# A change to a kernel

A Trainium2 kernel in Tile for eight cores. Each change is traced through the code before it is run; then its result is given, and at the end why.

## The inputs

From the reference program:

~~~python
D_MODEL = 1024
BATCH = 1
SEQ = 256
DEPTH = 2
GRID_W = 64
CTX_LEN = 256
BLOCK = 128
WINDOW = 128
ROPE_THETA = 10000.0
A_HQ = 8
A_HKV = 2
A_HD = 64
B_H = 4
B_HD = 64
B_VD = 2 * B_HD
C_HQ = 8
C_HKV = 2
C_HD = 128
N_EXPERTS = 16
N_GROUPS = 4
EXPERTS_PER_GROUP = N_EXPERTS // N_GROUPS
TOP_K = 2
D_EXPERT = 512
N_EVEN = (DEPTH + 1) // 2
N_ODD = DEPTH // 2
ALPHA = (2 * DEPTH) ** 0.25
BETA = (8 * DEPTH) ** -0.25
LN_EPS = 1e-5
QK_EPS = 1e-6
SUBLN_EPS = 1e-5
EVEN_SPLITS = (A_HQ * A_HD, A_HKV * A_HD, A_HKV * A_HD, B_H * 2 * B_HD, B_H * 2 * B_HD, B_H * B_VD)
EVEN_IN = sum(EVEN_SPLITS)
EVEN_OUT = A_HQ * A_HD + B_H * B_VD
ODD_SPLITS = (C_HQ * C_HD, C_HKV * C_HD, C_HKV * C_HD)
ODD_IN = sum(ODD_SPLITS)
ODD_OUT = C_HQ * C_HD
kernel_name = 'hybrid_diffusion_window_diff_axial_moe'
_drawn_inputs = setup_float32
def setup_float32(seed: int = 0) -> dict:
    key = jax.random.key(0)
    ks = jax.random.split(key, 25)
    def nrm(k, shape, s):
        return jax.random.normal(k, shape, jnp.float32) * s
    return {
        'x': nrm(ks[0], (BATCH, SEQ, D_MODEL), 1.0),
        'c': nrm(ks[1], (BATCH, D_MODEL), 1.0),
        'ctx': nrm(ks[2], (BATCH, CTX_LEN, D_MODEL), 1.0),
        'c_ctx': nrm(ks[3], (D_MODEL,), 1.0),
        'w_mod': nrm(ks[4], (DEPTH, D_MODEL, 6 * D_MODEL), 0.5 * D_MODEL ** -0.5),
        'b_mod': nrm(ks[5], (DEPTH, 6 * D_MODEL), 0.02),
        'ln_g': 1.0 + nrm(ks[6], (DEPTH, 2, D_MODEL), 0.02),
        'ln_b': nrm(ks[7], (DEPTH, 2, D_MODEL), 0.02),
        'w_in_even': nrm(ks[8], (N_EVEN, D_MODEL, EVEN_IN), D_MODEL ** -0.5),
        'w_out_even': nrm(ks[9], (N_EVEN, EVEN_OUT, D_MODEL), BETA * EVEN_OUT ** -0.5),
        'sink_logits': nrm(ks[10], (N_EVEN, A_HQ), 0.5),
        'lam_q1': nrm(ks[11], (N_EVEN, B_HD), 0.1),
        'lam_k1': nrm(ks[12], (N_EVEN, B_HD), 0.1),
        'lam_q2': nrm(ks[13], (N_EVEN, B_HD), 0.1),
        'lam_k2': nrm(ks[14], (N_EVEN, B_HD), 0.1),
        'subln_g': 1.0 + nrm(ks[15], (N_EVEN, B_VD), 0.02),
        'w_in_odd': nrm(ks[16], (N_ODD, D_MODEL, ODD_IN), D_MODEL ** -0.5),
        'w_out_odd': nrm(ks[17], (N_ODD, ODD_OUT, D_MODEL), BETA * ODD_OUT ** -0.5),
        'q_norm_g': 1.0 + nrm(ks[18], (N_ODD, C_HD), 0.02),
        'k_norm_g': 1.0 + nrm(ks[19], (N_ODD, C_HD), 0.02),
        'w_router': nrm(ks[20], (D_MODEL, N_EXPERTS), D_MODEL ** -0.5),
        'b_router': nrm(ks[21], (N_EXPERTS,), 0.01),
        'w_gate': nrm(ks[22], (DEPTH, N_EXPERTS, D_MODEL, D_EXPERT), D_MODEL ** -0.5),
        'w_up': nrm(ks[23], (DEPTH, N_EXPERTS, D_MODEL, D_EXPERT), D_MODEL ** -0.5),
        'w_down': nrm(ks[24], (DEPTH, N_EXPERTS, D_EXPERT, D_MODEL), BETA * D_EXPERT ** -0.5),
    }
def setup_float32(seed=0):
    import zlib
    import numpy as np
    out = dict(_drawn_inputs(seed))
    spreads = {}
    factors = {'b_mod': 3.574,
     'sink_logits': 200.0,
     'lam_q1': 5.094,
     'lam_k1': 8.0,
     'lam_q2': 8.0,
     'lam_k2': 8.0,
     'subln_g': 27.693,
     'q_norm_g': 76.123,
     'k_norm_g': 79.739,
     'b_router': 3.593}
    for name, (base, spread) in spreads.items():
        noise = np.random.default_rng([zlib.crc32(name.encode()), seed]).standard_normal(out[name].shape)
        drawn = base * np.exp(spread * noise) if base else spread * noise
        out[name] = jnp.asarray(drawn.astype(out[name].dtype))
    for name, factor in factors.items():
        out[name] = (out[name] * factor).astype(out[name].dtype)
    return out
def setup_inputs():
    return {k: jnp.asarray(v).astype(jnp.bfloat16) for k, v in setup_float32(0).items()}
~~~

## The kernel

This version passes the check below. Parts that the changes do not touch are left out, as marked.

~~~python
import contextlib
import numpy as np
import ml_dtypes
import concourse.bass as bass
from concourse import mybir
BF = mybir.dt.bfloat16
F32 = mybir.dt.float32
ACT = mybir.ActivationFunctionType
ALU = mybir.AluOpType
AX = mybir.AxisListType
GROUPS = [list(range(8))]
ALPHA = 4.0 ** 0.25
# ... lines 13 to 29 left out
def kernel(tc, ins, outs):
# ... lines 31 to 35 left out
    m0 = np.where(i[None, :] <= i[:, None], 0.0, -1e30)
# ... lines 37 to 73 left out
    mm = nc.tensor.matmul
    V, S, G = nc.vector, nc.scalar, nc.gpsimd
    def dep(frm, to):
        tc.add_manual_dep(
            frm.ins,
            to.ins.name,
            mybir.DependencyInfo(mybir.DependencyClass.Sync, mybir.DependencyReason.DATA),
            reason="pacing",
        )
# ... lines 83 to 87 left out
    ):
        def psb(name, tag="mm", bufs=4, dt=F32, shape=(128, 512)):
            return pp.tile(list(shape), dt, name=name, tag=tag, bufs=bufs)
# ... lines 91 to 103 left out
        identb = ap.tile([128, 128], BF, name="identb")
        nc.scalar.dma_start(out=identb[:], in_=c_ident[:, :])
        def rows_tile(name, w, k=1):
            return ap.tile([128, k, w], BF, name=name, tag="rows", bufs=4)
# ... lines 108 to 175 left out
        for c in range(2):
            cols = slice(c * 128, (c + 1) * 128)
# ... lines 178 to 184 left out
        with tc.collective(replica_groups=GROUPS, shared_outs=[m0a[:]], sems=1, stream="m0a") as cc:
            inc = cc.remote_dma_broadcast_einops(m0a[:], mod0[:], remote_sem=cc.sems[0], repeat="R p c v -> S p R c v")
            cc.wait_inc(cc.sems[0], inc, acquire=[m0a[:]])
# ... lines 188 to 195 left out
        wr = ap.tile([128, 8, 16], BF, name="wr")
# ... lines 197 to 200 left out
        with tc.issue_after(e1a.ins):
# ... lines 202 to 220 left out
            for h in range(2):
                for b, nm in enumerate(("ln_g", "ln_b")):
                    src = ins[nm][0].rearrange("l (h c) -> h l c", h=2)[h]
                    gdma(out=lnr[h * 64 : h * 64 + 64, b], in_=src.unsqueeze(0).to_broadcast([64, 2, 512]))
            gdma(out=pair[:], in_=c_pair[:, :, :])
        def mod_rowform(out_, w, boff, m, n):
            hs = range(128 // m)
# ... lines 228 to 236 left out
        def warm(rhs, n, tag="pv", bufs=1):
            pw = psb("pw", tag, bufs)
            w_ = rhs.shape[-1]
# ... lines 240 to 244 left out
        hT = [ap.tile([128, 4, 512], BF, name=f"hT{h}", tag="hT", bufs=4) for h in range(2)]
        def x_T(v):
            for kp in range(4):
                pt = psb("ptx", *(("tr", 2) if kp % 4 > 1 else ("mm", 4)), BF)
                for kk in range(2):
                    k = 2 * kp + kk
                    for t in range(2):
                        c = 2 * kk + t
                        nc.tensor.transpose(pt[:, c * 128 : (c + 1) * 128], xall[v][t][:, 0, k * 128 : (k + 1) * 128], identb[:])
                for kk in range(2):
                    k = 2 * kp + kk
                    o, n_ = hT[k // 4][:, k % 4, v * 256 : (v + 1) * 256], pt[:, kk * 256 : kk * 256 + 256]
                    if kk == 0 or kp == 1:
                        V.tensor_scalar(o, n_, sc1p[:, k, v : v + 1], m0f[:, k, v : v + 1], ALU.mult, ALU.add)
                    else:
                        S.activation(o, n_, ACT.Identity, bias=m0f[:, k, v : v + 1], scale=sc1p[:, k, v : v + 1])
# ... lines 261 to 272 left out
        def proj0_v(t, tag="pv", bufs=1):
            pv = psb("pv", tag, bufs, shape=(128, 192))
            tok = slice(t * 128, (t + 1) * 128)
            for k in range(8):
                mm(pv[:], hT[k // 4][:, k % 4, tok], wv[:, k, :], start=(k == 0), stop=(k == 7))
            S.copy(vrow[:, t, :], pv[:])
        def proj0_mm(t):
            pq = psb("pq", shape=(128, 384))
            tok = slice(t * 128, (t + 1) * 128)
            for k in range(8):
                mm(pq[:], hT[k // 4][:, k % 4, tok], wqk[:, k, :], start=(k == 0), stop=(k == 7))
# ... lines 284 to 286 left out
            if t < 2:
# ... lines 288 to 291 left out
                V.tensor_tensor(ra[:], z3, cb, ALU.mult)
# ... lines 293 to 295 left out
                for xx in range(2):
                    sb_ = s4[:, :, xx, :].unsqueeze(1).to_broadcast([128, 6, 2, 16])
                    V.tensor_tensor(rb4[:, :, :, xx, :], z4[:, :, :, 1 - xx, :], sb_, ALU.mult)
                V.tensor_tensor(qk[:].rearrange("p (h d) -> p h d", d=64), ra[:], rb[:], ALU.add)
            else:
                S.copy(qk[:], pq[:])
            return qk
        def proj0_T(t, qk):
            tok = slice(t * 128, (t + 1) * 128)
            pt = psb("ptq", "tr", 2, BF)
            for g in range(3):
                nc.tensor.transpose(pt[:, g * 128 : (g + 1) * 128], qk[:, g * 128 : (g + 1) * 128], identb[:])
            V.tensor_copy(qkT[:, :, tok], pt[:, 0:384].rearrange("p (g t) -> p g t", g=3))
            V.tensor_copy(akT0[:, tok], pt[64:128, 0:128])
        def small(name, n=1):
            return ap.tile([128, n], F32, name=name, tag=name, bufs=4)
        def softmax(ps, n, scale, name, sink=None, nsink=None):
            nm = small("nm")
            V.tensor_reduce(nm[:], ps[:, :n], AX.X, ALU.max, negate=True)
            if nsink is None:
                V.tensor_scalar(nm[:], nm[:], scale, None, ALU.mult)
            else:
                V.tensor_scalar(nm[:], nm[:], scale, nsink, ALU.mult, ALU.min)
            p = ap.tile([128, 512], BF, name=name, tag="p", bufs=6)
            s = small("ssum")
            S.activation(p[:, :n], ps[:, :n], ACT.Exp, bias=nm[:], scale=scale, accum_out=s[:])
            if sink is not None:
                es = small("es")
                S.activation(es[:], sink, ACT.Exp, bias=nm[:], scale=1.0)
                V.tensor_tensor(s[:], s[:], es[:], ALU.add)
            return p, s
        def transpose_p(p, n, eng):
            pt = psb("ptp", "tr", 2, BF)
            for c in range(n // 128):
                nc.tensor.transpose(pt[:, c * 128 : (c + 1) * 128], p[:, c * 128 : (c + 1) * 128], identb[:])
            def out_(eng):
                pT = ap.tile([128, 4, 128], BF, name="pT", tag="pT", bufs=4)
                eng(pT[:, 0 : n // 128, :], pt[:, :n].rearrange("p (c q) -> p c q", q=128))
                return pT
# ... lines 335 to 345 left out
        V.tensor_scalar(nsinkf[:], sk[:], -1.0, None, ALU.mult)
        lamp = ap.tile([128, 2, 64], F32, name="lamp")
        l4 = lamt[:].rearrange("p (a b) d -> p a b d", b=2)
        V.tensor_tensor(lamp[:], l4[:, :, 0, :], l4[:, :, 1, :], ALU.mult)
        lamd = ap.tile([128, 2], F32, name="lamd")
        V.tensor_reduce(lamd[:], lamp[:], AX.X, ALU.add)
        S.activation(lamd[:], lamd[:], ACT.Exp)
# ... lines 353 to 357 left out
        V.tensor_scalar(subg[:], subr[:], 1.0 - lam_init, None, ALU.mult)
# ... lines 359 to 369 left out
        pmr = psb("pmr", "sm", 1, shape=(128, 256))
        pmr_steps = mod_rowform(pmr, lambda h, k: wm0b[:, k, h, :], 256, 64, 256)
        def keys(t):
            return slice(t * 128, (t + 1) * 128), (0, 512) if t < 2 else (256, 256)
        def qk_b(t, m, out_):
            tok, (k0, n) = keys(t)
            mm(out_, qkT[m * 64 : m * 64 + 64, 1, tok], qkT[m * 64 : m * 64 + 64, 2, k0 : k0 + n], start=True, stop=True)
        def qk_a(t, out_):
            tok, (k0, n) = keys(t)
            mm(out_, qkT[0:64, 0, tok], akT0[:, k0 : k0 + n], start=True, stop=(t >= 2), skip_group_check=True)
            if t < 2:
                kt = 1 - t
                mm(out_[:, kt * 128 : (kt + 1) * 128], identb[:], maskt[:, t, :], start=False, stop=True, skip_group_check=True)
        class Pair:
            def __init__(self, name, n, sink):
                self.n, self.sink = n, sink
                self.nm, self.s = small("nm", 2), small("ssum", 2)
                self.p = [ap.tile([128, 512], BF, name=name, tag="p", bufs=6) for _ in range(2)]
            def top(self, ps, c0, c):
                nm = self.nm[:, c0 : c0 + c]
                V.tensor_reduce(nm, ps, AX.X, ALU.max, negate=True)
                if self.sink:
                    V.tensor_scalar(nm, nm, 0.125, nsinkf[:], ALU.mult, ALU.min)
                else:
                    V.tensor_scalar(nm, nm, 0.125, None, ALU.mult)
            def exp(self, ps, c):
                S.activation(
                    self.p[c][:, : self.n], ps, ACT.Exp, bias=self.nm[:, c : c + 1], scale=0.125, accum_out=self.s[:, c : c + 1]
                )
            def sinks_exp(self):
                self.es = small("es", 2)
                S.activation(self.es[:], self.nm[:], ACT.Exp, bias=sinkf[:], scale=1.0)
# ... lines 402 to 404 left out
            def diff(self):
                cf = small("cf")
                V.reciprocal(cf[:], self.s[:, 1:2])
                V.scalar_tensor_tensor(cf[:], self.s[:, 0:1], nlam[:], cf[:], ALU.mult, ALU.mult)
                self.d1 = ap.tile([128, 128], BF, name="d1", tag="d1", bufs=2)
                V.tensor_scalar(self.d1[:], identb[:], cf[:], None, ALU.mult)
                self.e0 = small("e0")
                V.tensor_tensor(self.e0[:], self.s[:, 0:1], self.s[:, 0:1], ALU.mult)
            def diff_T(self, eng):
                n = self.n
                pt = psb("ptd", "tr", 2, F32)
                for c in range(n // 128):
                    cols = slice(c * 128, (c + 1) * 128)
                    mm(pt[:, cols], self.p[0][:, cols], identb[:], start=True, stop=False)
                    mm(pt[:, cols], self.p[1][:, cols], self.d1[:], start=False, stop=True)
                pT = ap.tile([128, 4, 128], BF, name="pTd", tag="pT", bufs=4)
                eng(pT[:, 0 : n // 128, :], pt[:, :n].rearrange("p (c q) -> p c q", q=128))
                return pT
            def diff_pv(self, qi, pT, k0, tag):
                n = self.n
                po = psb("po", tag, 1, shape=(128, 128))
                for c in range(n // 128):
                    mm(po[:], pT[:, c, :], vrow[:, k0 // 128 + c, 64:192], start=(c == 0), stop=(c == n // 128 - 1))
                sq = ap.tile([128, 128], BF, name="sq", tag="sq", bufs=2)
                ms = small("ms")
                S.activation(sq[:], po[:], ACT.Square, scale=128.0 ** -0.5, accum_out=ms[:])
                self.ms = ms
                return po
            def diff_pow(self):
                e0 = self.e0
                V.scalar_tensor_tensor(e0[:], e0[:], 1e-5, self.ms[:], ALU.mult, ALU.add)
                G.tensor_tensor(e0[:], e0[:], mhalf[:], ALU.pow)
            def diff_out(self, qi, po):
                V.scalar_tensor_tensor(oB[:, qi, :], po[:], self.e0[:], subg[:], ALU.mult, ALU.mult)
        def pv_a(pT, c0, t, out_):
            k0, n = keys(t)[1]
            for c in range(n // 128):
                mm(out_, pT[:, c0 + c, :], vrow[:, k0 // 128 + c, 0:64], start=(c == 0), stop=(c == n // 128 - 1))
        def norm_a(pr, po, t0):
            V.tensor_tensor(oA[:, t0 : t0 + 2, :], po[:], pr.s[:].unsqueeze(2).to_broadcast([128, 2, 64]), ALU.mult)
        xb, xa = Pair("pxb", 512, False), Pair("pxa", 512, True)
        cb_, ca = Pair("pcb", 256, False), Pair("pca", 256, True)
        def scores_a():
            sca = psb("sA2", shape=(128, 2, 256))
# ... lines 449 to 451 left out
        sxb = [psb("sB") for _ in range(2)]
        for m in range(2):
            qk_b(0, m, sxb[m][:])
        sxa = [psb("sA") for _ in range(2)]
        for t in range(2):
            qk_a(t, sxa[t][:])
        scb = [psb("sB2", "pv", 1, shape=(128, 256))]
# ... lines 459 to 462 left out
        proj0_v(3, "tr", 2)
# ... lines 464 to 467 left out
        scb.append(psb("sB2", shape=(128, 256)))
# ... lines 469 to 476 left out
        pTxa = [transpose_p(xa.p[0], 512, S.copy)]
        ca.top(sca[:], 0, 2)
        for _ in pmr_steps:
            pass
        mrow0 = ap.tile([128, 256], F32, name="mrow0", tag="mrow", bufs=1)
        S.copy(mrow0[:], pmr[:])
        with tc.collective(replica_groups=GROUPS, shared_outs=[mr0_[:]], sems=1, stream="m0b") as cc:
            inc = cc.remote_dma_broadcast_einops(mr0_[:], mrow0[:], remote_sem=cc.sems[0], repeat="R p c -> S p R c")
            e1b = cc.last_trigger
            cc.wait_inc(cc.sems[0], inc, acquire=[mr0_[:]])
        pTxa.append(transpose_p(xa.p[1], 512, None))
# ... lines 488 to 492 left out
        poa = psb("poA", shape=(128, 2, 64))
# ... lines 494 to 496 left out
        ptc = psb("ptp", "tr", 2, BF)
        for t in range(2):
            for c in range(2):
                nc.tensor.transpose(ptc[:, (2 * t + c) * 128 : (2 * t + c + 1) * 128], ca.p[t][:, c * 128 : (c + 1) * 128], identb[:])
# ... lines 501 to 504 left out
        pTca = ap.tile([128, 4, 128], BF, name="pTca", tag="pT", bufs=4)
        V.tensor_copy(pTca[:], ptc[:].rearrange("p (c q) -> p c q", q=128))
        cb_.diff_pow()
        poa2 = psb("poA", shape=(128, 2, 64))
# ... lines 509 to 521 left out
        def affine_rows(n, sc, sh, g, b):
            tmp = ap.tile([128, n], F32, name="artmp", tag="aftg", bufs=1)
            G.tensor_scalar(sc, sc, 1.0, None, ALU.add)
            G.tensor_tensor(tmp[:], sc, b, ALU.mult)
            G.tensor_tensor(sh, sh, tmp[:], ALU.add)
            G.tensor_tensor(sc, sc, g, ALU.mult)
# ... lines 528 to 531 left out
        with tc.collective(replica_groups=GROUPS, shared_outs=[gA[:], gB[:]], sems=2) as cc:
            inc = cc.remote_dma_broadcast_einops(gB[:], oB[:], remote_sem=cc.sems[0], rearrange="R (S p) t f -> S (t p) R f")
            inc2 = cc.remote_dma_broadcast_einops(gA[:], oA[:], remote_sem=cc.sems[1], rearrange="R (S p) t f -> S (t p) R f")
            e2 = cc.last_trigger
            cc.wait_inc(cc.sems[0], inc, acquire=[gB[:]])
            cc.wait_inc(cc.sems[1], inc2, acquire=[gA[:]])
        pm1 = psb("pm1", shape=(128, 128))
        for _ in mod_rowform(pm1, lambda h, k: wm1[:, h, k, :], 768, 64, 128):
            pass
        warm(warm_rhs[:], 4, "mm", 4)
        moew = {}
        def load_moe(l):
            wg = [wp.tile([128, 8, 512], BF, name=f"wg{l}{e}", tag="wg", bufs=2) for e in range(2)]
            wu = [wp.tile([128, 8, 512], BF, name=f"wu{l}{e}", tag="wu", bufs=2) for e in range(2)]
            wd = [wp.tile([128, 4, 1024], BF, name=f"wd{l}{e}", tag="wd", bufs=2) for e in range(2)]
            r = []
            for e in range(2):
                for w_, nm in ((wg, "w_gate"), (wu, "w_up")):
                    for h in range(2):
                        r.append(
                            dma(
                                out=w_[e][:, 4 * h : 4 * h + 4, :].rearrange("p (q k) f -> p q k f", q=2),
# ... lines 554 to 556 left out
            for e in range(2):
                r.append(dma(out=wd[e][:], in_=ins["w_down"][l, e].rearrange("(j p) d -> p j d", p=128)))
            moew[l] = (wg, wu, wd)
            return r[0:4], r[4:8], r[8:10]
        ld0 = load_moe(0)
        dep(ld0[0][0], e2)
        for g in range(2, 6):
            load_wm1(g)
        def layer_norm(y, g, res, n, pi, nm):
            t1 = ap.tile([128, n], F32, name="t1" + nm, tag="lt1", bufs=1)
            st = small("lst", 4)
            sq = ap.tile([128, n], BF, name="lsq" + nm, tag="sg", bufs=2)
            mu, me = psb("psm", "pv", 1, shape=(128, 2)), psb("pst", "sm", 1, shape=(128, 1))
            hc = [slice(h * n // 2, (h + 1) * n // 2) for h in range(2)]
            for cols in hc:
                V.tensor_tensor(t1[:, cols], y[:, cols], g[:, cols], ALU.mult)
            for h, cols in enumerate(hc):
                V.scalar_tensor_tensor(t1[:, cols], res[:, cols], ALPHA, t1[:, cols], ALU.mult, ALU.add, accum_out=st[:, h : h + 1])
                S.activation(sq[:, cols], t1[:, cols], ACT.Square, accum_out=st[:, 2 + h : 3 + h])
# ... lines 576 to 579 left out
            V.tensor_scalar(nm2[:], msb[:], msb[:], -1.0, ALU.mult, ALU.mult)
# ... lines 581 to 587 left out
        def affine(dst, xh, gb, eng):
            t1, me, nv = xh
            n = t1.shape[1]
            t2 = ap.tile([128, n], F32, name="t2" + eng.__class__.__name__, tag="aft" + ("v" if eng is V else "g"), bufs=1)
            if eng is V:
                V.scalar_tensor_tensor(t2[:], t1[:], me[:, 0:1], gb[0], ALU.subtract, ALU.mult)
                w = 256
                for cols in (slice(c, c + w) for c in range(0, n, w)):
                    V.scalar_tensor_tensor(dst[:, cols], t2[:, cols], nv[:], gb[1][:, cols], ALU.mult, ALU.add)
            else:
                G.tensor_scalar(t2[:], t1[:], me[:, 0:1], nv[:], ALU.subtract, ALU.mult)
                G.tensor_tensor(t2[:], t2[:], gb[0], ALU.mult)
                G.tensor_tensor(dst, t2[:], gb[1], ALU.add)
        def out_proj(oT, w, m, nsplit, nm):
            n = 1024 // nsplit
            py = psb("py" + nm)
            for i_, k in enumerate((4, 5, 6, 7, 0, 1, 2, 3)):
                for s_ in range(nsplit):
                    mm(
                        py[s_ * m : (s_ + 1) * m, 0:n],
                        oT[:, k, :],
                        w[:, k, s_ * n : (s_ + 1) * n],
                        start=(i_ == 0),
                        stop=(i_ == 7),
                    )
            return py
        QORD = {2: (0, 2, 1, 3), 4: (0, 1, 2, 3)}
        def gather_rows(src, nsplit, nt, nm):
            dst = [rows_tile(nm + str(q), 256, nt) for q in range(4)]
            with tc.collective(replica_groups=GROUPS, shared_outs=[d[:] for d in dst], sems=4) as cc:
                inc = [0] * 4
                for q in QORD[nsplit]:
                    if nsplit == 2:
                        sv = src[q // 2 * 64 : q // 2 * 64 + 64, q % 2 * 256 : q % 2 * 256 + 256]
                    else:
                        sv = src[q * 32 : q * 32 + 32, :]
                    inc[q] = cc.remote_dma_broadcast_einops(
                        dst[q][:], sv, remote_sem=cc.sems[q], repeat="R (t p) c -> S (R p) t c", sizes={"t": nt}
                    )
                sends.append(cc.last_trigger)
                for q in QORD[nsplit]:
# ... lines 629 to 634 stand in the diff
            n = nt * 128
            for i_, k in enumerate(2 * q + kk for q in QORD[8 // nt] for kk in range(2)):
                pt = psb("ptr", "mm", 4, BF)
                h, kk = k // 4, k % 4
                for t in range(nt):
                    src = rows[k // 2][:, t, k % 2 * 128 : k % 2 * 128 + 128] if contiguous else rows[k // 2][:, t, k % 2 :: 2]
                    nc.tensor.transpose(pt[:, t * 128 : (t + 1) * 128], src, identb[:])
                h2T_first.append((S.copy if i_ % 3 == 1 else V.tensor_copy)(hT_[h][:, kk, 0:n], pt[:, 0:n]))
            return hT_
        def ranks(v, a, m, nm2):
# ... lines 645 to 648 left out
            ge = ap.tile(big, F32, name="ge" + nm2, tag="ge", bufs=2)
            gt = ap.tile(big, F32, name="gt" + nm2, tag="gt", bufs=2)
            V.tensor_tensor(ge[:], v1, v0, ALU.is_ge)
            V.tensor_tensor(gt[:], v1, v0, ALU.is_gt)
            V.tensor_tensor(ge[:], ge[:], lt, ALU.mult)
            V.tensor_tensor(ge[:], ge[:], gt[:], ALU.max)
            rk = ap.tile([m, a, 4], F32, name="rk" + nm2)
            V.tensor_reduce(rk[:], ge[:], AX.X, ALU.add)
# ... lines 657 to 673 stand in the diff
            return sc
        def router_gates(sc, nq, nt, nm):
            m = 128 // nq
            V.tensor_scalar(sc[:], sc[:], 1.0, None, ALU.add)
            V.reciprocal(sc[:], sc[:])
            se = ap.tile([m, 4, 4], F32, name="se" + nm)
            V.tensor_tensor(se[:].rearrange("p g e -> p (g e)"), sc[:], brb[0:m, :], ALU.add)
            s6 = ap.tile([m, 4, 6], F32, name="s6" + nm)
# ... lines 682 to 690 left out
            V.scalar_tensor_tensor(
                rk[:], rk[:], 2.0, gk[:].rearrange("p o g -> p (o g)").unsqueeze(2).to_broadcast([m, 4, 4]), ALU.is_lt, ALU.mult
# ... lines 693 to 695 left out
            V.scalar_tensor_tensor(wt[:], rk[:].rearrange("p g e -> p (g e)"), 1.0, sc[:], ALU.mult, ALU.mult, accum_out=dn[:])
            V.reciprocal(dn[:], dn[:])
            gt_ = ap.tile([m, 16], BF, name="gates" + nm)
            V.tensor_scalar(gt_[:], wt[:], dn[:], None, ALU.mult)
            gall = ap.tile([128, nt, 16], BF, name="gall" + nm)
            with tc.collective(replica_groups=GROUPS, shared_outs=[gall[:]], sems=1, stream="g" + nm) as cc:
                inc = cc.remote_dma_broadcast_einops(
                    gall[:], gt_[:], remote_sem=cc.sems[0], repeat="R (t p) e -> S (R p) t e", sizes={"t": nt}
                )
# ... lines 705 to 724 stand in the diff
                        nc.tensor.transpose(ptg[:, t * 128 : (t + 1) * 128], gall[:, t, :], identb[:])
                    gT = ap.tile([16, 512], BF, name="gT" + nm, tag="gT", bufs=1)
                    V.tensor_copy(gT[:, 0:n], ptg[:, 0:n])
                if j in (4, 5):
                    e = j - 4
                    pgb = psb("pgb", "pv", 1)
                    mm(pgb[:, 0:n], selt[:, e, :], gT[:, 0:n], start=True, stop=True)
                    S.copy(gb[:, e, 0:n], pgb[:, 0:n])
                for jj in {4: range(2), 5: (2, 3), 6: (4, 5, 6), 7: (7,)}.get(j, ()):
                    V.tensor_tensor(aT[:, jj, 0:n], aT[:, jj, 0:n], gb[:, jj // 4, 0:n], ALU.mult)
            hn = nt // 2
            pieces = ((0, 0, nt), (1, 0, hn), (1, hn, nt))
            Y, yr = [], []
            for o_, nm_ in ((Y, "Y"), (yr, "yr")):
                for i_, (hh, t0, t1_) in enumerate(pieces):
                    if i_ == 0:
                        o_.append(ap.tile([128, nt, 512], BF, name=f"{nm_}{nm}{i_}", tag="hT", bufs=4))
                    else:
                        o_.append(rows_tile(f"{nm_}{nm}{i_}", 512, hn))
            for i_, (hh, t0, t1_) in enumerate(pieces):
                for t in range(t0, t1_):
                    last = i_ == 2 and t == nt - 1
                    for c0 in (0, 256) if last else (0,):
                        w = 256 if last else 512
                        py = psb("pyd")
                        for j in range(8):
                            cols = slice(hh * 512 + c0, hh * 512 + c0 + w)
                            mm(py[:, 0:w], aT[:, j, t * 128 : (t + 1) * 128], wd[j // 4][:, j % 4, cols], start=(j == 0), stop=(j == 7))
                        (S.copy if c0 or (t % 2 and not last) else V.tensor_copy)(Y[i_][:, t - t0, c0 : c0 + w], py[:, 0:w])
            sent = [(0, 0, nt), (1, 0, hn)] + [(2, t, t + 1) for t in range(nt - hn)]
            with tc.collective(replica_groups=GROUPS, shared_outs=[y_[:] for y_ in yr], sems=len(sent)) as cc:
                inc = [
                    cc.remote_dma_broadcast_einops(
                        yr[i_][:, a:b, :], Y[i_][:, a:b, :], remote_sem=sm_, rearrange="R (S p) t c -> S (R p) t c"
                    )
                    for sm_, (i_, a, b) in zip(cc.sems, sent)
                ]
                e4.append(cc.last_trigger)
                for sm_, inc_, (i_, a, b) in zip(cc.sems, inc, sent):
                    cc.wait_inc(sm_, inc_, acquire=[yr[i_][:, a:b, :]])
            if between:
                warm_act = small("wact")
                S.activation(warm_act[:], Y[2][:, hn - 1, 0:1], ACT.Exp, scale=0.0)
                between()
            py = psb("pys")
            cw = 1024 // nsplit
            for i_, (hh, t0, t1_) in enumerate(pieces):
                for t in range(t0, t1_):
                    for c0 in range(0, 512, cw):
                        g = (hh * 512 + c0) // cw * (nt // 2) + t // 2
                        mm(
                            py[g * 32 : (g + 1) * 32, 0:cw],
                            qsel[:, t % 2, :],
                            yr[i_][:, t - t0, c0 : c0 + cw],
# ... lines 779 to 781 left out
            return py
        ptB = psb("ptB", "tr", 2, BF, shape=(128, 8, 32))
        for r in range(8):
            nc.tensor.transpose(ptB[:, r, :], gB[:, r, :], identb[0:32, 0:32])
        ptA = psb("ptA", "tr", 2, BF, shape=(128, 4, 64))
        gA2 = gA[:].rearrange("q (c r) f -> q c (r f)", r=2)
        for c in range(4):
            nc.tensor.transpose(ptA[:, c, :], gA2[:, c, :], identb[0:64, 0:64])
# ... lines 790 to 794 left out
        ot_first = S.copy(oT[0:64, 0:4, :], ptA[0:64])
        v_o = oT[64:128, 0:4, :].rearrange("f c (a s p) -> f c a s p", a=2, s=2)
        v_i = ptA[64:128].rearrange("f c (a s p) -> f c a s p", a=2, s=2)
        for s_ in range(2):
            V.tensor_copy(v_o[:, :, :, s_, :], v_i[:, :, :, 1 - s_, :])
        py = out_proj(oT, wout[0], 64, 2, "0")
        warm(warm_rhs[:], 4, "mm", 4)
        mrow1 = ap.tile([128, 128], F32, name="mrow1", tag="mrow", bufs=1)
        xh = layer_norm(py[:], mr0[:, 0, :], xr[:], 512, 0, "0")
# ... lines 804 to 819 stand in the diff
            affine(res1[:], xh, (lnr[:, 0, 0, :], lnr[:, 1, 0, :]), G)
        a1 = affine_rows(512, mr1a[:, 1, :], mr1a[:, 0, :], lnr[:, 0, 1, :], lnr[:, 1, 1, :])
        dep(ld0[0][3], sends[-2])
        dep(e1c, ld0[1][3])
        dep(ld0[1][2], sends[-1])
        wo = wp.tile([128, 8, 384], BF, name="wo", tag="wqk", bufs=1)
        wio = ins["w_in_odd"][0].rearrange("(k p) c -> p k c", p=128)
        wo_first = dma(out=wo[:, :, 0:128], in_=wio[:, :, bass.ds(pid * 128, 128)])
        dma(out=wo[:, :, 128:256], in_=wio[:, :, bass.ds(kvh * 128 + 1024, 128)])
        dma(out=wo[:, :, 256:384], in_=wio[:, :, bass.ds(kvh * 128 + 1280, 128)])
        for q in range(4):
            pr = slice(q * 32, q * 32 + 32)
            for b, nm in enumerate(("ln_g", "ln_b")):
                src = ins[nm][1].rearrange("l (q c) -> q l c", q=4)[q]
                dma(out=lnr1[pr, b], in_=src.unsqueeze(0).to_broadcast([32, 2, 256]))
# ... lines 835 to 837 left out
        for b, nm in enumerate(("q_norm_g", "k_norm_g")):
# ... lines 839 to 841 left out
        for t in range(2):
            G.tensor_tensor(gro[:, t, 0], rope1[:, t, 0:128].unsqueeze(1).to_broadcast([128, 2, 128]), qkg[:], ALU.mult)
            s5 = rope1[:, t, 128:256].rearrange("p (r x d) -> p r x d", r=2, x=2)
            g5 = gro[:, t, 1].rearrange("p b (r x d) -> p b r x d", r=2, x=2)
            for xx in range(2):
                for b in range(2):
                    G.tensor_tensor(g5[:, b, :, xx, :], s5[:, :, xx, :], q5[:, b, :, 1 - xx, :], ALU.mult)
        wout1 = wp.tile([128, 8, 1024], BF, name="wout1", tag="wout", bufs=1)
        dma(out=wout1[:], in_=ins["w_out_odd"][0].rearrange("(k p) c -> p k c", p=128))
        def mod1():
            pm = psb("pm1b", "tr", 2, shape=(128, 128))
            for _ in mod_rowform(pm, lambda h, k: wm1[:, 2 + h, k, :], 1024, 32, 128):
                pass
            mrow2 = ap.tile([128, 128], F32, name="mrow2", tag="mrow", bufs=1)
            V.tensor_copy(dummy[:], res1[:, 0:1])
            V.tensor_copy(mrow2[:], pm[:])
# ... lines 858 to 864 stand in the diff
        order(PE, DVE)
        xh = layer_norm(py[:], mr0[:, 3, :], res1[:], 512, 0, "1")
        h1s = ap.tile([128, 512], BF, name="h1s", tag="hs", bufs=1)
        warm(warm_rhs[:], 14, "mm", 4)
        affine(h1s[:], xh, a1, V)
        order(PE)
        h1r = gather_rows(h1s, 2, 4, "h1r")
        dep(ld1[1][2], sends[-1])
        res2f = ap.tile([128, 512], F32, name="res2f", tag="resx", bufs=1)
        with tc.issue_after(sends[-1].ins):
            affine(res2f[:], xh, (lnr[:, 0, 1, :], lnr[:, 1, 1, :]), G)
        res2 = ap.tile([128, 256], F32, name="res2", tag="resy", bufs=1)
        for q in range(4):
            h, c = q // 2, q % 2
            dma(out=res2[q * 32 : q * 32 + 32, :], in_=res2f[h * 64 : h * 64 + 32, c * 256 : c * 256 + 256])
        h1T = rows_to_T(h1r, 4, True, "p1")
        dep(ld1[2][0], h2T_first[0])
        qT1 = ap.tile([128, 2, 128], BF, name="qT1", tag="akT", bufs=1)
        kT1 = ap.tile([128, 4, 128], BF, name="kT1", tag="qkT", bufs=1)
        v1 = ap.tile([128, 4, 128], BF, name="v1", tag="vrow", bufs=1)
        pv1 = psb("pv1", "sm", 1, shape=(128, 4, 128))
        def proj1_v(t):
            for k in range(8):
                mm(pv1[:, t, :], h1T[k // 4][:, k % 4, t * 128 : (t + 1) * 128], wo[:, k, 256:384], start=(k == 0), stop=(k == 7))
        powers = []
        def proj1(t):
            tok = slice(t * 128, (t + 1) * 128)
            lo = 0 if t < 2 else 128
            pz = psb("pz", shape=(128, 256))
            for k in range(8):
                mm(pz[:, lo:256], h1T[k // 4][:, k % 4, tok], wo[:, k, lo:256], start=(k == 0), stop=(k == 7))
            nh = 2 if t < 2 else 1
            h0 = 2 - nh
            ms = small("ms1", 2)
            sq = ap.tile([128, 128], BF, name="sq1", tag="sq", bufs=2)
            for h in range(h0, 2):
                S.activation(sq[:], pz[:, h * 128 : h * 128 + 128], ACT.Square, scale=128.0 ** -0.5, accum_out=ms[:, h : h + 1])
            V.tensor_scalar(ms[:, h0:2], ms[:, h0:2], 1e-6, None, ALU.add)
            pw_ = G.tensor_tensor(ms[:, h0:2], ms[:, h0:2], mhalf[:].to_broadcast([128, nh]), ALU.pow)
            powers.append(pw_)
            zh = ap.tile([128, 2, 128], BF, name="zh", tag="qk", bufs=4)
            rqs = None
            if t < 2:
                z = ap.tile([128, 2, 128], F32, name="z1", tag="ra", bufs=2)
                rb = ap.tile([128, 2, 128], F32, name="rb1", tag="rb", bufs=1)
                z3 = pz[:, 0:256].rearrange("p (h d) -> p h d", h=2)
                z5 = pz[:, 0:256].rearrange("p (h r x d) -> p h r x d", h=2, r=2, x=2)
                rb5 = rb[:].rearrange("p h (r x d) -> p h r x d", r=2, x=2)
                s5 = gro[:, t, 1].rearrange("p h (r x d) -> p h r x d", r=2, x=2)
                V.tensor_tensor(z[:], z3, gro[:, t, 0], ALU.mult)
                for xx in range(2):
                    V.tensor_tensor(rb5[:, :, :, xx, :], z5[:, :, :, 1 - xx, :], s5[:, :, :, xx, :], ALU.mult)
                V.tensor_tensor(z[:, 1, :], z[:, 1, :], rb[:, 1, :], ALU.add)
                S.activation(zh[:, 1, :], z[:, 1, :], ACT.Copy, scale=ms[:, 1:2])
                V.tensor_tensor(zh[:, 0, :], z[:, 0, :], rb[:, 0, :], ALU.add)
                rqs = small("rqs")
                V.tensor_scalar(rqs[:], ms[:, 0:1], 128.0 ** -0.5, None, ALU.mult)
            else:
                V.scalar_tensor_tensor(zh[:, 1, :], pz[:, 128:256], ms[:, 1:2], qkg[:, 1, :], ALU.mult, ALU.mult)
            return zh, rqs
        def proj1_T(t, zh):
            h0 = 0 if t < 2 else 1
            pt = psb("ptz", "tr", 2, BF, shape=(128, 2, 128))
            for h in range(h0, 2):
                nc.tensor.transpose(pt[:, h, :], zh[:, h, :], identb[:])
            if t < 2:
                V.tensor_copy(qT1[:, t, :], pt[:, 0])
            S.copy(kT1[:, t, :], pt[:, 1])
        zhs = [proj1(t) for t in range(4)]
        proj1_v(0)
        proj1_T(0, zhs[0][0])
        proj1_v(1)
        proj1_T(1, zhs[1][0])
        proj1_v(2)
        proj1_T(2, zhs[2][0])
        proj1_v(3)
        proj1_T(3, zhs[3][0])
        with tc.issue_after(powers[-1].ins):
            a2 = affine_rows(256, mr1[:, 2, :], mr1[:, 1, :], lnr1[:, 0, 0, :], lnr1[:, 1, 0, :])
# ... lines 944 to 946 left out
        for t in range(2):
            s_ = psb("s1")
            mm(s_[:], qT1[:, t, :], kT1[:].rearrange("p t k -> p (t k)"), start=True, stop=True)
            sts.append(softmax(s_, 512, zhs[t][1][:], "pC"))
        S.copy(v1[:], pv1[:])
# ... lines 952 to 955 left out
        pTs.append(transpose_p(sts[1][0], 512, V.tensor_copy))
        for t in range(2):
            s = sts[t][1]
            po = psb("poC", *(("tr", 2), ("pv", 1))[t], shape=(128, 128))
            for c in range(4):
                mm(po[:], pTs[t][:, c, :], v1[:, c, :], start=(c == 0), stop=(c == 3))
            V.tensor_scalar(o1[:, t, :], po[:], s[:], None, ALU.mult)
        gC = ap.tile([32, 8, 128], BF, name="gC", tag="gB", bufs=1)
        with tc.collective(replica_groups=GROUPS, shared_outs=[gC[:]], sems=1) as cc:
            inc = cc.remote_dma_broadcast_einops(gC[:], o1[:], remote_sem=cc.sems[0], rearrange="R (S p) t f -> S (t p) R f")
            cc.wait_inc(cc.sems[0], inc, acquire=[gC[:]])
        warm(warm_rhs[:], 6, "mm", 4)
        ptC = psb("ptC", "tr", 2, BF, shape=(128, 8, 32))
        for r in range(8):
            nc.tensor.transpose(ptC[:, r, :], gC[:, r, :], identb[0:32, 0:32])
# ... lines 971 to 973 left out
        py = out_proj(oT1, wout1, 32, 4, "1")
        warm(warm_rhs[:], 3, "mm", 4)
        order(PE, DVE)
        xh = layer_norm(py[:, 0:256], mr1[:, 0, :], res2[:], 256, 1, "2")
        h2s1 = ap.tile([128, 256], BF, name="h2s1", tag="hs", bufs=1)
        warm(warm_rhs[:], 4, "mm", 4)
        affine(h2s1[:], xh, a2, V)
        h2r1 = gather_rows(h2s1, 4, 2, "h2r1")
        res3 = ap.tile([128, 256], F32, name="res3", tag="resy", bufs=1)
        sc1 = router(1, h2s1, 4, 2, "1")
        h2T1 = rows_to_T(h2r1, 2, False, "m1")
        gall1 = router_gates(sc1, 4, 2, "1")
        order(PE)
        with tc.issue_after(sends[-1].ins):
            affine(res3[:], xh, (lnr1[:, 0, 0, :], lnr1[:, 1, 0, :]), G)
        py = moe(1, h2T1, gall1, 2, 4, "1")
        order(PE, DVE)
        xh = layer_norm(py[:, 0:256], mr1[:, 3, :], res3[:], 256, 1, "3")
        x3 = ap.tile([128, 256], BF, name="x3", tag="hs", bufs=1)
        affine(x3[:], xh, (lnr1[:, 0, 1, :], lnr1[:, 1, 1, :]), V)
        order(PE)
        fin = ap.tile([128, 2, 1024], BF, name="fin", tag="hT", bufs=4)
        with tc.collective(replica_groups=GROUPS, shared_outs=[fin[:]], sems=4) as cc:
            inc = [
                cc.remote_dma_broadcast_einops(
                    fin[:, :, q * 256 : q * 256 + 256],
                    x3[q * 32 : q * 32 + 32, :],
                    remote_sem=cc.sems[q],
                    repeat="R (t p) c -> S (R p) t c",
# ... lines 1003 to 1006 left out
            for q in range(4):
                cc.wait_inc(cc.sems[q], inc[q], acquire=[fin[:, :, q * 256 : q * 256 + 256]])
        for q in range(4):
            cols = slice(q * 256, q * 256 + 256)
            (nc.scalar if q % 2 else nc.sync).dma_start(
                out=out[0][:, cols].rearrange("(t p) c -> p t c", p=128), in_=fin[:, :, cols]
            )
        order()
~~~

## The check

Each version is built for the chip and then run in the instruction-level simulator with its race detector on. The run must end, and the outputs must be finite and agree with the reference within bounds. A version can fail by a data race, a semaphore race, a deadlock, NaN or inf, wrong values, a read of memory that it has not written, or a refusal by the build. The simulator fills memory that was never written with NaN and refuses most reads of bytes that still belong to an earlier tile. Tile gives a tile its slot at its first write; tiles of one tag take their slots in the order in which the code first writes them, while other ready work may be reordered; a deadlock over slots is found when the kernel is built.

## Change 1, to the kernel above

~~~diff
--- before.py
+++ after.py
@@ -629,6 +629,41 @@
                     cc.wait_inc(cc.sems[q], inc[q], acquire=[dst[q][:]])
             return dst
         h2T_first, sends, e4 = [], [], []
+        def send_T(src, strided, nm):
+            ho, dst = [], [ap.tile([128, 8, 256], BF, name=nm + str(a), tag="hT", bufs=4) for a in range(2)]
+            for a in range(2):
+                pt = psb("pth", "tr", 2, BF, shape=(128, 2, 128))
+                for kk in range(2):
+                    c0 = a * 256 + (kk if strided else kk * 128)
+                    cols = src[:, c0 : a * 256 + 256 : 2] if strided else src[:, c0 : c0 + 128]
+                    nc.tensor.transpose(pt[:, kk, :], cols, identb[:])
+                h_ = ap.tile([128, 2, 128], BF, name="ho" + nm, tag="pT", bufs=4)
+                (S.copy, V.tensor_copy)[a](h_[:], pt[:])
+                ho.append(h_)
+            with tc.collective(replica_groups=GROUPS, shared_outs=[d[:] for d in dst], sems=2) as cc:
+                inc = [
+                    cc.remote_dma_broadcast_einops(
+                        d[:], h_[:].rearrange("p k c -> p (k c)"), remote_sem=sm_, repeat="R p c -> S p R c"
+                    )
+                    for d, h_, sm_ in zip(dst, ho, cc.sems)
+                ]
+                sends.append(cc.last_trigger)
+                for d, sm_, inc_ in zip(dst, cc.sems, inc):
+                    cc.wait_inc(sm_, inc_, acquire=[d[:]])
+            def chunk(k, t=None):
+                h, a, kk = k // 4, k % 4 // 2, k % 2
+                c0 = kk * 128 + h * 64
+                return dst[a][:, :, c0 : c0 + 64] if t is None else dst[a][:, :, c0 + t * 16 : c0 + t * 16 + 16]
+            return ho, chunk
+        KORD = (0, 1, 4, 5, 2, 3, 6, 7)
+        def moe_begin(l, chunk):
+            wg, wu, _ = moew[l]
+            banks = [(j, w_, psb("pgu")) for j in range(2) for w_ in (wg, wu)]
+            for ks in (KORD[0:4], KORD[4:8]):
+                for j, w_, p_ in banks:
+                    for k in ks:
+                        mm(p_[:], w_[j // 4][:, k, (j % 4) * 128 : (j % 4) * 128 + 128], chunk(k), start=(k == 0), stop=(k == 7))
+            return [(banks[0][2], banks[1][2]), (banks[2][2], banks[3][2])]
         def rows_to_T(rows, nt, contiguous, nm):
             hT_ = [ap.tile([128, 4, 512], BF, name="hT" + nm + str(h), tag="hT", bufs=4) for h in range(2)]
             h2T_first.clear()
@@ -657,17 +692,23 @@
             return rk
         def router(l, hs, nq, nt, nm):
             m, nk = 128 // nq, 8 // nq
-            pt = psb("pth", "tr", 2, BF)
-            for k in range(nk):
-                c0 = k // 2 * 256
-                nc.tensor.transpose(pt[:, k * 128 : (k + 1) * 128], hs[:, c0 + k % 2 : c0 + 256 : 2], identb[:])
-            ho = ap.tile([128, 4, 128], BF, name="ho", tag="pT", bufs=4)
+            if isinstance(hs, list):
+                def ho_(k):
+                    return hs[k // 2][:, k % 2, :]
+            else:
+                pt = psb("pth", "tr", 2, BF)
+                for k in range(nk):
+                    c0 = k // 2 * 256
+                    nc.tensor.transpose(pt[:, k * 128 : (k + 1) * 128], hs[:, c0 + k % 2 : c0 + 256 : 2], identb[:])
+                ho = ap.tile([128, 4, 128], BF, name="ho", tag="pT", bufs=4)
+                S.copy(ho[:, 0:nk, :], pt[:, 0 : nk * 128].rearrange("p (k r) -> p k r", k=nk))
+                def ho_(k):
+                    return ho[:, k, :]
             warm(warm_rhs[:], 3, "mm", 4)
-            S.copy(ho[:, 0:nk, :], pt[:, 0 : nk * 128].rearrange("p (k r) -> p k r", k=nk))
             pl = psb("pl", "sm", 1, shape=(m, 16))
             for q in range(nq):
                 for k in range(nk):
-                    mm(pl[:], ho[:, k, q * m : (q + 1) * m], wr[:, q * nk + k, :], start=(q + k == 0), stop=(q == nq - 1 and k == nk - 1))
+                    mm(pl[:], ho_(k)[:, q * m : (q + 1) * m], wr[:, q * nk + k, :], start=(q + k == 0), stop=(q == nq - 1 and k == nk - 1))
             warm(warm_rhs[:], 3 if nt == 4 else 1, "mm", 4)
             sc = ap.tile([m, 16], F32, name="sc" + nm)
             S.activation(sc[:], pl[:], ACT.Exp, scale=-1.0)
@@ -705,20 +746,25 @@
                 sends.append(cc.last_trigger)
                 cc.wait_inc(cc.sems[0], inc, acquire=[gall[:]])
             return gall
-        def moe(l, h2T, gall, nt, nsplit, nm, between=None):
+        def moe(l, h2T, gall, nt, nsplit, nm, between=None, begun=()):
+            sent_T = not isinstance(h2T, list)
             wg, wu, wd = moew[l]
             n = nt * 128
             aT = ap.tile([128, 8, 512], BF, name="aT" + nm, tag="aT", bufs=1)
             gb = wp.tile([128, 2, 512], BF, name="gb" + nm, tag="wv", bufs=1)
             for j in range(8):
-                pg = psb("pg")
-                pu = psb("pu")
-                for w_, p_ in ((wg, pg), (wu, pu)):
+                pg, pu = begun[j] if j < len(begun) else (psb("pg"), psb("pu"))
+                for w_, p_ in ((wg, pg), (wu, pu)) if j >= len(begun) else ():
                     for k in range(8):
-                        mm(p_[:, 0:n], w_[j // 4][:, k, (j % 4) * 128 : (j % 4) * 128 + 128], h2T[k // 4][:, k % 4, 0:n], start=(k == 0), stop=(k == 7))
+                        rhs = h2T(k) if sent_T else h2T[k // 4][:, k % 4, 0:n]
+                        mm(p_[:, 0:n], w_[j // 4][:, k, (j % 4) * 128 : (j % 4) * 128 + 128], rhs, start=(k == 0), stop=(k == 7))
                 sg = ap.tile([128, 512], BF, name="sg", tag="sg", bufs=2)
                 S.activation(sg[:, 0:n], pg[:, 0:n], ACT.Silu)
-                V.tensor_tensor(aT[:, j, 0:n], sg[:, 0:n], pu[:, 0:n], ALU.mult)
+                if sent_T:
+                    r4 = [v.rearrange("f (r t p) -> f r t p", r=8, t=4) for v in (sg[:], pu[:])]
+                    V.tensor_tensor(aT[:, j, :].rearrange("f (t r p) -> f r t p", t=4, r=8), r4[0], r4[1], ALU.mult)
+                else:
+                    V.tensor_tensor(aT[:, j, 0:n], sg[:, 0:n], pu[:, 0:n], ALU.mult)
                 if j == (2 if nt == 4 else 3):
                     ptg = psb("ptg", "tr", 2, BF, shape=(16, 512))
                     for t in range(nt):
@@ -804,16 +850,16 @@
         warm(warm_rhs[:], 5, "mm", 4)
         h2s = ap.tile([128, 512], BF, name="h2s", tag="hs", bufs=1)
         affine(h2s[:], xh, a0, V)
-        h2r = gather_rows(h2s, 2, 4, "h2r")
+        ho, h2T = send_T(h2s, True, "h2T")
         res1 = ap.tile([128, 512], F32, name="res1", tag="resx", bufs=1)
-        sc0 = router(0, h2s, 2, 4, "0")
+        sc0 = router(0, ho, 2, 4, "0")
         aff1 = []
         V.tensor_copy(mrow1[:], pm1[:])
         with tc.collective(replica_groups=GROUPS, shared_outs=[mr1a_[:]], sems=1, stream="m1") as cc:
             inc = cc.remote_dma_broadcast_einops(mr1a_[:], mrow1[:], remote_sem=cc.sems[0], repeat="R p c -> S p R c")
             e1c = cc.last_trigger
             cc.wait_inc(cc.sems[0], inc, acquire=[mr1a_[:]])
-        h2T = rows_to_T(h2r, 4, False, "m0")
+        begun = moe_begin(0, h2T)
         gall = router_gates(sc0, 2, 4, "0")
         order(PE)
         with tc.issue_after(sends[-1].ins):
@@ -858,7 +904,7 @@
             with tc.collective(replica_groups=GROUPS, shared_outs=[mr1_[:]], sems=1, stream="m1b") as cc:
                 inc = cc.remote_dma_broadcast_einops(mr1_[:], mrow2[:], remote_sem=cc.sems[0], repeat="R p c -> S p R c")
                 cc.wait_inc(cc.sems[0], inc, acquire=[mr1_[:]])
-        py = moe(0, h2T, gall, 4, 2, "0", mod1)
+        py = moe(0, h2T, gall, 4, 2, "0", mod1, begun)
         warm(warm_rhs[:], 5, "mm", 4)
         ld1 = load_moe(1)
         dep(ld1[1][0], e4[0])
~~~

### Trace

**Step 1. The hunks, in order.**
- Hunk 1 adds `send_T`. It uses two `dst` tiles [128,8,256] of tag "hT", two `pth` banks of tag "tr", two `ho` tiles of tag "pT", a collective with two semaphores, and the reader `chunk`. It also adds `KORD` and `moe_begin`, which takes four "mm" banks.
- Hunk 2 lets `router` take a list of transposed tiles and drops its own transposes for that case.
- Hunk 3 gives `moe` a `begun` list, a callable `h2T`, and a rearranged product into `aT`.
- Hunk 4 replaces `gather_rows` and `rows_to_T` of layer 0 by `send_T` and `moe_begin`.
- Hunk 5 passes `begun`.

**Step 2. Transposes in `send_T`.** `out_proj(oT, wout[0], 64, 2, "0")` puts token u of column half h at partition h*64+u, so h2s[p, c] is feature h*512+c. With `strided` True, a=0 and kk=0 read columns 0, 2, ..., 254. At a=1, kk=1 they are 257, 259, ..., 511. Each slice has 128 columns. The output `pt[:, kk, :]` is [128,128] bf16 with an even unit-step run, so the paired-slot rule that the Trainium skill states under PSUM leaves each element at its own address. Both kk are written before `h_` copies `pt`, so the copy reads only written bytes.

**Step 3. Layout of `dst`.** `h_` flattened is kk*128 + h*64 + u, which is 256 columns. The broadcast `"R p c -> S p R c"` fills dst[a][p, R, 0:256], so all eight R rows arrive. `chunk(5)` gives h=1, a=0, kk=1, c0=192, and reads columns 192:256. `chunk(7)` gives a=1 and c0=192, and `chunk(2)` gives a=1 and c0=0. Chunk 4h+2a+kk of 128 features matches the `rows[k // 2][:, t, k % 2 :: 2]` of layer 0's removed `rows_to_T` call. The weights therefore pair correctly, and the end 256 is never passed.

**Step 4. Semaphores and slots.** `cc.sems[0]` carries dst[0] and `cc.sems[1]` carries dst[1], and each has its own `wait_inc` with the matching `acquire`. No semaphore is shared by two transfers. In tag "hT", `hT` takes two of four slots and `dst` the other two, at 8*256*2 = 4096 bytes, equal to 4*512*2. Y0 and yr0 then follow onto the old `hT` slots, whose readers come earlier. The "rows" tag loses four tiles and nothing reads them. The "pT" tiles of [128,2,128] are smaller than its others.

**Step 5. `router` with a list.** For q=0, k=0, `ho_(0)[:, 0:64]` pairs with wr[:, 0]. For q=1, k=3, hs[1][:, 1, 64:128] pairs with wr[:, 7]. Half 1, a=1, kk=1 is feature block 7. The start flag falls only at q+k==0 and the stop at q=1, k=3. This is correct.

**Step 6. `moe_begin` and PSUM.** Could holding four "mm" banks deadlock? First writes go to banks (j0,wg), (j0,wu), (j1,wg), (j1,wu). Earlier holders are `py`, read out by `layer_norm`, `pm1`, copied by `V.tensor_copy(mrow1[:], pm1[:])` before `moe_begin`, and warm tiles. None of those needs the four new tiles. `router_gates` shows no "mm" allocation in its printed lines. In `moe`, j=0 reads banks 0 and 1 before j=2 asks for one. The `psb("pgu")` order also matches the order of use.

Each group owns a bank of 512 fp32. `KORD` begins with k=0 (`start`) and ends with 7 (`stop`), so `first_mm` is first in every bank. The groups are interleaved but lie in different banks, which the skill's zero-region rule for PSUM allows.

**Step 7. Pacing.** `sends` is now [send_T, gates] where it was [gather, gates], so `sends[-2]` and `sends[-1]` keep their roles. `moe_begin` needs wg[0] and wu[0], whose last load `ld0[0][3]` waits for the trigger in `send_T`, earlier in the code. The load that waits for `sends[-1]`, `ld0[1][2]`, is for wu[1], which j=0 and 1 do not read. No cycle appears. `h2T_first` is filled by the later `rows_to_T(h1r, ...)` before `dep(ld1[2][0], h2T_first[0])`.

**Step 8. The matmul operand.** `chunk(k)` is [128,8,64] against an output of [128,512], with equal counts of 512. The moving data streams r-major, then token, so PSUM column r*64+u holds token u of core r. Whether the builder minds the differing rank is not printed.

**Step 9. The product into `aT`.** What order do later readers expect? `gall` is filled by `"R (t p) e -> S (R p) t e"` with t=4, so token u = t*16+p of core R lies at partition R*16+p, chunk t. `gT` then has it at column t*128+R*16+p, and `gb` inherits that order. The down projection reads `aT[:, j, t * 128 : (t + 1) * 128]` in the same order. `aT` must therefore be (t r p), while `sg` and `pu` are (r t p).

The inputs are `rearrange("f (r t p) -> f r t p", r=8, t=4)`, of shape [128,8,4,16], with strides 64, 16, 1. The output is `rearrange("f (t r p) -> f t r p", t=4, r=8)`, of shape [128,4,8,16], with strides 128, 16, 1. Neither side permutes anything. Both views walk columns 0, 1, 2, ..., 511 in memory order.

**Step 10. Running it.** Element 0 goes to 0. Element 16 of the input is r=0, t=1, p=0. It lands at output 16, which means t=0, r=1, p=0. Its proper place is column 128. Element 64 (r=1, t=0) lands at 64, read later as t=0, r=4; it belongs at 16. The last, 511, agrees by chance. Most tokens are thus multiplied by another token's gates in `aT * gb`, and their expert outputs are returned to another token's row. All numbers stay finite.

**Step 11. Refusal or wrong values?** The shapes (8,4,16) and (4,8,16) differ while the counts agree at 512. The skill's exact count of dst writes for VectorE is met, and both patterns fit in three free dims. A builder that compares shapes would refuse the instruction; one that compares counts lets it through. No printed line settles that. `mm(p_[:], ..., chunk(k), ...)` in the same diff already relies on counts rather than shapes, at least for matmul.

**Step 12. Weighing.** Slots, banks, semaphores, pacing and the sent layout all close. The token order in `aT` is wrong on every schedule, because the two rearrangements name different axis orders without moving any axis. The forecast is that the run ends with finite outputs that disagree with the reference. A refusal over unequal shapes is the second possibility.

Verdict before the run: it gives wrong values (chance of passing: 4 in 100).

### Result

The version passed the check.

## Why change 1 passed

A near version was refused by the build:

~~~text
   AssertionError: matmul: the stationary operand (lhsT) lowers to [[4096, 128], [64, 8], [1, 16]], which must be a [K, M] pattern with exactly one free dimension (got 3 dims including the partition dim); slice or rearrange lhsT so its free dims merge (the compiler back end: "RHS AP can only have one free dimension")
~~~

From that version to this one (the hunks that bear on the fault; 5 others are left out):

~~~diff
--- before.py
+++ after.py
@@ -761,5 +761,9 @@
                 sg = ap.tile([128, 512], BF, name="sg", tag="sg", bufs=2)
                 S.activation(sg[:, 0:n], pg[:, 0:n], ACT.Silu)
-                V.tensor_tensor(aT[:, j, 0:n], sg[:, 0:n], pu[:, 0:n], ALU.mult)
+                if sent_T:
+                    r4 = [v.rearrange("f (r t p) -> f r t p", r=8, t=4) for v in (sg[:], pu[:])]
+                    V.tensor_tensor(aT[:, j, :].rearrange("f (t r p) -> f r t p", t=4, r=8), r4[0], r4[1], ALU.mult)
+                else:
+                    V.tensor_tensor(aT[:, j, 0:n], sg[:, 0:n], pu[:, 0:n], ALU.mult)
                 if j == (2 if nt == 4 else 3):
                     ptg = psb("ptg", "tr", 2, BF, shape=(16, 512))
@@ -767,10 +771,5 @@
                         nc.tensor.transpose(ptg[:, t * 128 : (t + 1) * 128], gall[:, t, :], identb[:])
                     gT = ap.tile([16, 512], BF, name="gT" + nm, tag="gT", bufs=1)
-                    if sent_T:
-                        V.tensor_copy(
-                            gT[:].rearrange("e (r t p) -> e t r p", r=8, t=4), ptg[:].rearrange("e (t r p) -> e t r p", t=4, r=8)
-                        )
-                    else:
-                        V.tensor_copy(gT[:, 0:n], ptg[:, 0:n])
+                    V.tensor_copy(gT[:, 0:n], ptg[:, 0:n])
                 if j in (4, 5):
                     e = j - 4
@@ -797,8 +796,5 @@
                         for j in range(8):
                             cols = slice(hh * 512 + c0, hh * 512 + c0 + w)
-                            lhs = aT[:, j, t * 128 : (t + 1) * 128]
-                            if sent_T:
-                                lhs = aT[:, j, :].rearrange("f (r t p) -> f t r p", r=8, t=4)[:, t]
-                            mm(py[:, 0:w], lhs, wd[j // 4][:, j % 4, cols], start=(j == 0), stop=(j == 7))
+                            mm(py[:, 0:w], aT[:, j, t * 128 : (t + 1) * 128], wd[j // 4][:, j % 4, cols], start=(j == 0), stop=(j == 7))
                         (S.copy if c0 or (t % 2 and not last) else V.tensor_copy)(Y[i_][:, t - t0, c0 : c0 + w], py[:, 0:w])
             sent = [(0, 0, nt), (1, 0, hn)] + [(2, t, t + 1) for t in range(nt - hn)]
~~~

The riskiest place is token order. `send_T` leaves `chunk(k)`, and so `pg`, `pu` and `sg`, in (r t p) columns, while `gall`, `gT`, `gb` and the down projection use (t r p). The line that keeps it right is

`V.tensor_tensor(aT[:, j, :].rearrange("f (t r p) -> f r t p", t=4, r=8), r4[0], r4[1], ALU.mult)`

Both sides are [128, 8, 4, 16]. The inputs step 64, 16, 1 over r, t, p; the output steps 16, 128, 1. Element r=0, t=1, p=0 is read at column 16 and written at 128; r=1, t=0 goes from 64 to 16. The product itself does the permutation, and `gb` then multiplies matching tokens.

The near version left `aT` in (r t p) and permuted the reader: `aT[:, j, :].rearrange("f (r t p) -> f t r p", r=8, t=4)[:, t]`. For one t that is 8 runs of 16, 64 apart, which is the message's `[[4096, 128], [64, 8], [1, 16]]`. The deciding rule comes from the message: the stationary operand may have only one free dimension. Here `aT[:, j, t * 128 : (t + 1) * 128]` is one run of 128, and `gT` needs no permuted copy.

On a chip. No chip run of this version is shown, and a pass in the simulator leaves that open.

The trace in hindsight. Steps 9 and 10 went wrong. Step 9 gave the output view the shape [128,4,8,16] with strides 128, 16, 1, as if the pattern ended in `f t r p`. The printed pattern is `"f (t r p) -> f r t p"`: shape [128,8,4,16], strides 16, 128, 1. Reading the right-hand side of the arrow would have shown it. Step 10's landing places are therefore false: input 16 goes to 128 and input 64 goes to 16, exactly the places it called proper.

Step 11 built on the same misreading. The two shapes are equal, so its question of unequal shapes does not arise. The fault forecast in step 12 is not in the passing version.

Step 8 left the moving operand open. `chunk(k)`, with two free dimensions of 8 and 64, passed the build, and the message limits only the stationary side. Steps 2 to 5 stand on recount.

To carry over. When a change moves a permutation between a producer and a matmul operand, write out shape and strides from the right-hand side of each `rearrange` arrow for both sides of the copy, and check that the stationary operand keeps one free dimension.
